# A change to a kernel

A Trainium2 kernel in raw Bass. Each change is traced through the code before it is run; then its result is given, and at the end why.

## The inputs

From the reference program:

~~~python
D_MODEL = 1024
BATCH = 1
SEQ = 1024
DEPTH = 1
GRID_W = 64
WIN_R = 8
WIN_C = 16
NA_HEADS = 8
NA_HEAD_DIM = D_MODEL // 16
NA_WIDTH = NA_HEADS * NA_HEAD_DIM
GLA_HEADS = 4
GLA_DK = D_MODEL // 16
GLA_DV = D_MODEL // 8
GLA_KEY_WIDTH = GLA_HEADS * GLA_DK
GLA_VAL_WIDTH = GLA_HEADS * GLA_DV
GLA_RANK = 16
GLA_TAU = 16.0
HGRN_HEADS = 4
HGRN_DK = 128
HGRN_DV = D_MODEL // 8
HGRN_KEY_WIDTH = HGRN_HEADS * HGRN_DK
HGRN_VAL_WIDTH = HGRN_HEADS * HGRN_DV
CHUNK = 16
N_BRANCHES = 3
PROJ_SIZES = (NA_WIDTH, NA_WIDTH, NA_WIDTH,
              GLA_KEY_WIDTH, GLA_KEY_WIDTH, GLA_VAL_WIDTH, GLA_VAL_WIDTH, 2 * GLA_RANK,
              HGRN_KEY_WIDTH, 2 * HGRN_KEY_WIDTH, HGRN_VAL_WIDTH, HGRN_VAL_WIDTH,
              N_BRANCHES * D_MODEL)
PROJ_WIDTH = sum(PROJ_SIZES)
FFN_HIDDEN = ((8 * D_MODEL // 3 + 255) // 256) * 256
N_MOD = 6
RMS_EPS = 1e-6
NEG_INF = -1e30
F_FLOOR = 1e-30
kernel_name = 'hybrid_na_gla_hgrn2_encoder'
_drawn_inputs = setup_inputs
def setup_inputs(seed: int = 0) -> dict:
    key = jax.random.key(seed)
    ks = jax.random.split(key, 24)
    nrm = lambda k, shape, scale: jax.random.normal(k, shape, jnp.float32) * scale
    return {
        'x': nrm(ks[0], (BATCH, SEQ, D_MODEL), 1.0),
        'c': nrm(ks[1], (BATCH, D_MODEL), 1.0),
        'w_ada': nrm(ks[2], (DEPTH, D_MODEL, N_MOD * D_MODEL), D_MODEL ** -0.5),
        'b_ada': nrm(ks[3], (DEPTH, N_MOD * D_MODEL), 0.02),
        'norm1_w': 1.0 + nrm(ks[4], (DEPTH, D_MODEL), 0.02),
        'w_in': nrm(ks[5], (DEPTH, D_MODEL, PROJ_WIDTH), D_MODEL ** -0.5),
        'na_rpb': nrm(ks[6], (DEPTH, NA_HEADS, 2 * WIN_R - 1, 2 * WIN_C - 1), 0.1),
        'gla_lr_up': nrm(ks[7], (DEPTH, 2, GLA_RANK, GLA_KEY_WIDTH), GLA_RANK ** -0.5),
        'gla_lr_bias': nrm(ks[8], (DEPTH, 2, GLA_KEY_WIDTH), 0.02),
        'gla_norm_w': 1.0 + nrm(ks[9], (DEPTH, GLA_DV), 0.02),
        'hgrn_lb_logits': nrm(ks[10], (DEPTH, 2 * HGRN_KEY_WIDTH), 1.0),
        'hgrn_norm_w': 1.0 + nrm(ks[11], (DEPTH, HGRN_DV), 0.02),
        'w_proj_na': nrm(ks[12], (DEPTH, NA_WIDTH, D_MODEL), NA_WIDTH ** -0.5),
        'w_proj_gla': nrm(ks[13], (DEPTH, GLA_VAL_WIDTH, D_MODEL), GLA_VAL_WIDTH ** -0.5),
        'w_proj_hgrn': nrm(ks[14], (DEPTH, HGRN_VAL_WIDTH, D_MODEL), HGRN_VAL_WIDTH ** -0.5),
        'w_out': nrm(ks[15], (DEPTH, D_MODEL, D_MODEL), D_MODEL ** -0.5),
        'norm2_w': 1.0 + nrm(ks[16], (DEPTH, D_MODEL), 0.02),
        'w_ffn_gate': nrm(ks[17], (DEPTH, D_MODEL, FFN_HIDDEN), D_MODEL ** -0.5),
        'w_ffn_up': nrm(ks[18], (DEPTH, D_MODEL, FFN_HIDDEN), D_MODEL ** -0.5),
        'w_ffn_down': nrm(ks[19], (DEPTH, FFN_HIDDEN, D_MODEL), FFN_HIDDEN ** -0.5),
        'final_norm_w': 1.0 + nrm(ks[20], (D_MODEL,), 0.02),
    }
def setup_inputs(seed=0):
    import zlib
    import numpy as np
    out = dict(_drawn_inputs(seed))
    spreads = {}
    factors = {'norm1_w': 4.489,
     'na_rpb': 79.175,
     'gla_lr_bias': 22.076,
     'gla_norm_w': 25.45,
     'hgrn_norm_w': 26.31,
     'norm2_w': 17.354,
     'final_norm_w': 24.605}
    for name, (base, spread) in spreads.items():
        noise = np.random.default_rng([zlib.crc32(name.encode()), seed]).standard_normal(out[name].shape)
        drawn = base * np.exp(spread * noise) if base else spread * noise
        out[name] = __import__('jax').numpy.asarray(drawn.astype(out[name].dtype))
    for name, factor in factors.items():
        out[name] = (out[name] * factor).astype(out[name].dtype)
    return out
~~~

## The kernel

This version passes the check below. Parts that the changes do not touch are left out, as marked.

~~~python
import concourse.bass as bass
from concourse import mybir
from contextlib import ExitStack
F32 = mybir.dt.float32
F32R = mybir.dt.float32r
U8 = mybir.dt.uint8
ACT = mybir.ActivationFunctionType
ALU = mybir.AluOpType
P = 128
D_MODEL = 1024
T = 1024
KD = 8
HALF = 512
NC = 8
LEVELS = [64, 32, 16, 8, 4, 2, 1]
NQ = 2 * len(LEVELS)
NADA = 16
EPS = 1e-6
F_FLOOR = 1e-30
LN_SPLIT = 2.0 ** -50
KF = 11
NEG_INF = -1e30
PC_C, PC_BADA, PC_N1, PC_N2, PC_NF, PC_GN, PC_HN, PC_LB, PC_ZB = 0, 8, 56, 64, 72, 80, 81, 82, 90
NPRM = 94
TRIPS = dict(pre=1, hgrn_in=1, hgrn=3, hgrn_last=1, gla=2, na=4, mid=1, merge=4, mid2=1, out=4, n2=1, up0=11, dn0=4, up1=11, dn1=4, fin=1)
TILES = dict(pre=2, hgrn_in=4, hgrn=8, hgrn_last=8, gla=8, na=4, merge=6, out=2, up0=2, dn0=2, up1=2, dn1=2)
PLAN = {
# ... lines 28 to 30 left out
    "gram_free1": (1, dict(hgrn=9, gla=18)),
    "misc_done": (0, dict(hgrn=6, gla=10, na=1)),
    "misc_free": (1, dict(hgrn=6, gla=10, na=1)),
    "dve_own": (0, dict(pre=37, hgrn=56, gla=50, na=27, merge=2, mid2=1, n2=10)),
    "act_own": (0, dict(pre=4, hgrn=23, gla=22, n2=1, fin=1)),
    "param_ready": (0, dict(pre=1)),
    "sig_ready": (0, dict(hgrn=4, gla=2)),
    "ln_in": (0, dict(hgrn=2, gla=2)),
    "ln_out": (0, dict(hgrn=2, gla=2)),
    "diff_ready": (0, dict(hgrn=2 + NQ, gla=2 + NQ)),
    "exp_ready": (0, dict(hgrn=2 + NQ, gla=2 + NQ)),
    "ksum_ready": (0, dict(hgrn=1)),
    "kdec_ready": (0, dict(hgrn=2, gla=2)),
# ... lines 44 to 83 left out
TALLY = {}
def trunk(nc, cvec, prm, masks, cmat, cmask, xt, w_ada, w_lr, w_in, w_proj, w_out, w_up, w_dn, lup, rpb, out):
# ... lines 86 to 88 left out
        for st in TRIPS:
# ... lines 90 to 92 left out
    with ctx:
        sems = {k: ctx.enter_context(nc.semaphore(k)) for k in PLAN if k != "tile"}
        sem = lambda name: ctx.enter_context(nc.semaphore(name))
# ... lines 96 to 107 left out
        pool_step, dve_step = sem("pool_step"), sem("dve_step")
        lr_ld = sem("lr_ld")
        cmask_ld = sem("cmask_ld")
        class Pass:
            def __init__(self, e, stage, i=0):
                self.e, self.st, self.i, self.n = e, stage, i, {}
            def at(self, name, n):
                return base[name][self.st] + PLAN[name][1].get(self.st, 0) * self.i + n
            def up(self, name):
                self.n[name] = self.n.get(name, 0) + 1
                return sems[name]
            def wait(self, name, n):
                v = self.at(name, n)
                if isinstance(v, int) and v <= 0:
                    return
                self.e.wait_ge(sems[name], v)
            def wait_dma(self, name, n):
                v = self.at(name, n) * 16
                if isinstance(v, int) and v <= 0:
                    return
                self.e.wait_ge(sems[name], v)
            def tile(self, j):
                return self.at("tile", j)
            def tile_half(self, j):
                b, k = base["tile"][self.st], TILES[self.st]
                return b // 2 + (k // 2) * self.i + j // 2
            def wait_evac(self, j):
                self.e.wait_ge(tile_free[j % 2], self.tile_half(j) + 1)
            def wait_tile(self, j):
                self.e.wait_ge(tile_done, self.tile(j) + 1)
            def free_tile(self, ins, j):
                ins.then_inc(tile_free[j % 2], 1)
                self.wait_evac(j)
            def own(self, ins, name):
                ins.then_inc(self.up(name), 1)
                self.e.wait_ge(sems[name], self.at(name, self.n[name]))
            def free(self, ins, name, use):
                ins.then_inc(sems[name], 1)
                self.e.wait_ge(sems[name], self.at(name, use + 1))
            def end(self):
                for k, v in self.n.items():
                    TALLY[(k, self.st)] = v
        start = -(-nc.sbuf_base // 32) * 32
        fence = ctx.enter_context(nc.sbuf_tensor("fence", [P, (nc.sbuf_usable_end - start) // 4 - 16], F32))
        del fence
        place = [start]
        def at(name, offset, shape, dt=F32):
            return nc.alloc_sbuf_tensor_at(name, shape, dt, offset=offset)
        def sb(name, shape, dt=F32):
            n = 1 if dt == U8 else 4
            for k in shape[1:]:
                n *= k
            place[0] += -(-n // 32) * 32
            return at(name, place[0] - -(-n // 32) * 32, shape, dt)
        WR = sb("WR", [P, 2, 2, KF, P], F32R)
        RAW = sb("RAW", [P, 2, KF, P])
        hs_at = place[0]
        HS = sb("HS", [P, 16, T], F32R)
        H2 = at("H2", hs_at, [P, 16, T])
        z_at = place[0]
        ZT = sb("ZT", [P, 26, T])
        BIG = at("BIG", z_at, [P, 24, T], F32R)
        px_at = z_at + 22 * T * 4
        PX = at("PX", px_at, [P, 2, NC, P + 1])
        CB = at("CB", px_at + 2 * NC * (P + 1) * 4, [P, T])
        LR = at("LR", px_at + (2 * NC * (P + 1) + T) * 4, [32, T])
        sb("rest_of_LR", [P, 16])
        PRM = sb("PRM", [P, NPRM])
        MOD = sb("MOD", [P, 48])
        SCL = sb("SCL", [P, 2, KD])
        MT = sb("MT", [P, 8])
        LB = sb("LB", [P, 2, 8])
        EP = sb("EP", [P, 2])
        MASK = sb("MASK", [P, len(LEVELS), P], U8)
        CM = sb("CM", [P, 2, P])
        LUP = sb("LUP", [32, 2, P])
        AN = sb("AN", [P, 2, NC])
        SM = sb("SM", [P, 16])
        MASKF = at("MASKF", hs_at + 10 * T * 4, [P, len(LEVELS), P])
        ONES, IDENT = CM[:, 0, :], CM[:, 1, :]
        zt = lambda k: ZT[:, k, :]
        PD = [ctx.enter_context(nc.psum_tensor(f"PD{j}", [P, T], F32)) for j in range(2)]
        PG = ctx.enter_context(nc.psum_tensor("PG", [P, T], F32))
        PM = ctx.enter_context(nc.psum_tensor("PM", [P, T], F32))
        gates_dr = nc.dram_tensor("gates_scratch", [24, P, T], F32).ap()
        o_dr = nc.dram_tensor("o_scratch", [12, P, T], F32).ap()
        y_dr = nc.dram_tensor("y_scratch", [8, P, T], F32).ap()
        lr_dr = nc.dram_tensor("lr_scratch", [32, T], F32).ap()
        bias_dr = nc.dram_tensor("bias_scratch", [8, P, 14 * 64], F32).ap()
        Q, K0, K1, F0, F1, V, G = range(7)
        XB = [7, 8, 9, 10]
        A0, VT0, KT0, KT1, QD0, QD1, S0, S1, GB = 11, 12, 13, 14, 15, 16, 17, 18, 19
        QRAW = KT0
        gV = [K1, V]
        gG = [G, 19]
        gA = [A0, 20]
        gVT = [VT0, 21]
        def blocks(ap, s):
            return ap.rearrange("p (b t) -> p b t", t=2 * s)
        def px_view(d, s):
            lo = 1 - d
            nb = P // (2 * s)
            v = PX[:, d, :, lo:lo + P].rearrange("p c (b t) -> p c b t", t=2 * s)
            r = PX[:, d, :, s:s + 2 * s * (nb - 1) + 1:2 * s] if nb > 1 else PX[:, d, :, s:s + 1]
            r = r.rearrange("p c (b o) -> p c b o", o=1).to_broadcast([P, NC, nb, 2 * s])
            return v, r
        def px_last(d):
            return PX[:, d, :, P:P + 1].to_broadcast([P, NC, P])
        NQT, NK, NV, NVT, NGB, NW = 0, 1, 2, 3, 11, 14
        NS = at("NS", z_at + 4 * T * 4, [P, 3, 5 * P])
        NPT = at("NPT", z_at + 6 * T * 4, [P, 2, 5 * P])
        NTR = at("NTR", z_at + 7424 * 4, [P, 2, 14 * 64])
        NTI = at("NTI", z_at + 9216 * 4, [P, 2, 5 * P])
        NCM = at("NCM", z_at + 10496 * 4, [P, 64 + 5 * P])
        def na_step(k):
            t = k % 8
            us = range(0, 4) if t < 2 else range(4, 8) if t > 5 else range(t - 2, t + 3)
            return k // 8, t, list(us)
# ... lines 226 to 228 left out
        def _(sp):
            sp.dma_start(PRM[:, :], prm).then_inc(const_ld, 16)
            sp.dma_start(CM[:, :, :], cmat).then_inc(const_ld, 16)
            sp.dma_start(MASKF[:, :, :], masks).then_inc(const_ld, 16)
            sp.dma_start(CB[:, :], cvec.to_broadcast([P, T])).then_inc(const_ld, 16)
            for k in range(4):
                sp.dma_start(ZT[:, 4 * k:4 * k + 4, :], w_ada[:, 4 * k:4 * k + 4, :]).then_inc(ada_pre[k], 16)
# ... lines 236 to 238 left out
            def load(c, j, src):
                sp.wait_ge(w_ready, c.tile(j) - 1)
                sp.dma_start(RAW[:, j % 2, 0:src.shape[2], :], src.rearrange("n p k m -> p (n k) m")
                             ).then_inc(w_raw[j % 2], 16)
            for st in ("hgrn_in", "hgrn", "hgrn_last", "gla", "na"):
                per, first = TILES[st], base["tile"][st] - TILES["pre"]
                with sp.Fori(0, TRIPS[st]) as i:
                    c = Pass(sp, st, i)
                    for j in range(per):
                        load(c, j, w_in[bass.ds(i * per + (first + j), 1)])
                        if st == "na" and j == 1:
                            c.wait("mod_ready", 0)
                            c.wait_evac(0)
                            for a in range(2):
                                sp.dma_start(ZT[:, NW + 4 * a:NW + 4 * a + 4, :],
                                             w_ada[:, bass.ds(i * 8 + (NADA + 4 * a), 4), :]).then_inc(sems[f"ada_ld{a}"], 16)
            for st, src, per in (("merge", w_proj, 6), ("out", w_out, 2), ("up0", w_up[0], 2), ("dn0", w_dn[0], 2),
                                 ("up1", w_up[1], 2), ("dn1", w_dn[1], 2)):
# ... lines 257 to 261 left out
        def _(pool):
            pool.sem_inc(w_raw[0], 16)
            for h in range(8):
                for r in range(2):
                    src = bass.AP(rpb.tensor, h * 15 * P + (1 - r) * P + 63, [[P, 14], [-1, 64], [1, 64]])
                    dst = bass.AP(bias_dr.tensor, (h * P + 64 * r) * 896, [[64, 14], [896, 64], [1, 64]])
                    pool.dma_start(dst, src).then_inc(rpb_st, 16)
            def split(slot, kt, n, half, inc):
                pool.wait_ge(w_raw[slot], 16 * (half + 1))
                if not (isinstance(n, int) and n - 1 <= 0):
                    pool.wait_ge(tile_done, n - 1)
                pool.sem_inc(pool_step, 1)
                raw, hi, lo = RAW[:, slot, 0:kt, :], WR[:, slot, 0, 0:kt, :], WR[:, slot, 1, 0:kt, :]
                pool.tensor_copy(hi, raw).then_inc(w_hi, inc)
                pool.wait_ge(w_hi, n + 1)
                pool.tensor_tensor(lo, raw, hi.bitcast(F32), ALU.subtract).then_inc(w_ready, inc)
# ... lines 278 to 285 left out
        def _(pe):
            def dense(c, j, kt, mov, lo_at, each=None):
                pe.wait_ge(w_ready, c.tile(j) + 1)
# ... lines 289 to 299 left out
            def sum_squares(c, src):
                for ct in range(KD):
                    c.wait("sq_ready", ct + 1)
                    for h in range(2):
                        last = pe.matmul(PG[:, h * HALF:(h + 1) * HALF], ONES, src(ct)[:, h * HALF:(h + 1) * HALF],
                                         start=(ct == 0), stop=(ct == KD - 1))
                    last.then_inc(c.up("sq_used"), 1)
            def total(c, acc):
                for h in range(2):
                    last = pe.matmul(PG[:, h * HALF:(h + 1) * HALF], ONES, acc[:, h * HALF:(h + 1) * HALF],
                                     start=True, stop=True)
                last.then_inc(c.up("sum_done"), 1)
# ... lines 312 to 324 left out
            def turn(c, src, use):
                c.wait("misc_free", use)
                for n in range(NC):
                    last = pe.transpose(PM[:, n * P:(n + 1) * P], src[:, n * P:(n + 1) * P], IDENT)
                last.then_inc(c.up("misc_done"), 1)
            def gram(c, use, lhs, rhs, rows):
                for h in range(2):
                    c.wait(f"gram_free{h}", use)
                    for n in range(4 * h, 4 * h + 4):
                        last = pe.matmul(PG[:, n * P:(n + 1) * P], lhs[rows, n * P:(n + 1) * P],
                                         rhs[rows, n * P:(n + 1) * P], start=True, stop=True)
                    last.then_inc(c.up("gram_done"), 1)
            def level(c, use, l, rows):
                s = LEVELS[l]
                xf, xb = zt(XB[2 * l % 4])[rows, :], zt(XB[2 * l % 4 + 1])[rows, :]
                for h in range(2):
                    c.wait(f"gram_free{h}", use)
                    for n in range(4 * h, 4 * h + 4):
                        cols = slice(n * P, (n + 1) * P)
                        to = blocks(PG[:, cols], s)
                        pe.matmul(to[:, :, s:], xf[:, cols], blocks(xf[:, cols], s)[:, :, s:], start=True, stop=True)
                        last = pe.matmul(to[:, :, 0:s], xb[:, cols], blocks(xb[:, cols], s)[:, :, 0:s],
                                         start=True, stop=True)
                    last.then_inc(c.up("gram_done"), 1)
            def states(c, use, d, heads):
                c.wait("misc_free", use)
                KT = zt(KT0 + d)
                for n in (range(0, 7) if d == 0 else range(1, 8)):
                    for m, (rows, vt) in enumerate(heads):
                        last = pe.matmul(PM[rows, n * P:(n + 1) * P], KT[:, n * P + rows.start:n * P + rows.stop],
                                         zt(vt)[:, n * P:(n + 1) * P], start=True, stop=True)
                last.then_inc(c.up("misc_done"), 1)
            def outputs(c, use, rows, vt, a):
                c.wait("misc_free", use)
                for n in range(NC):
                    cols = slice(n * P, (n + 1) * P)
                    terms = [(zt(vt)[:, cols], zt(a)[:, cols])]
                    if n > 0:
                        terms.append((zt(S0)[rows, cols], zt(QD0)[rows, cols]))
                    if n < NC - 1:
                        terms.append((zt(S1)[rows, cols], zt(QD1)[rows, cols]))
                    for m, (l, r) in enumerate(terms):
                        last = pe.matmul(PM[:, cols], l, r, start=(m == 0), stop=(m == len(terms) - 1))
                last.then_inc(c.up("misc_done"), 1)
            def head_sums(c, use, nth, sq):
                c.wait("osq_ready", nth + 1)
                for h in range(2):
                    c.wait(f"gram_free{h}", use)
                    pe.matmul(PG[:, h * HALF:(h + 1) * HALF], ONES, zt(sq)[:, h * HALF:(h + 1) * HALF],
                              start=True, stop=True).then_inc(c.up("gram_done"), 1)
            ALL = slice(0, P)
            c = Pass(pe, "hgrn_in")
# ... lines 377 to 379 left out
            def hgrn_head(c):
                c.wait_evac(-1)
                turn(c, zt(V), 0)
                dense(c, 0, KD, HS, KD)
                dense(c, 1, KD, HS, KD)
                for d in range(2):
                    c.wait("kdec_ready", d + 1)
                    turn(c, zt(F0 + d), 1 + d)
                c.wait("misc_free", 3)
                for d in range(2):
                    states(c, 3 + d, d, [(ALL, VT0)])
                c.wait("ksum_ready", 1)
                gram(c, 0, zt(V), zt(Q), ALL)
                for l in range(len(LEVELS)):
                    c.wait("x_ready", 2 * l + 2)
                    level(c, 1 + l, l, ALL)
                    if l < 6:
                        dense(c, 2 + l, KD, HS, KD)
                c.wait("attn_ready", 1)
                outputs(c, 5, ALL, VT0, A0)
                head_sums(c, 8, 0, A0)
                c.end()
# ... lines 402 to 404 left out
            ROWS = [slice(0, 64), slice(64, 128)]
            with pe.Fori(0, TRIPS["gla"]) as i:
# ... lines 407 to 409 left out
                for d in range(2):
                    c.wait("misc_free", d)
                    for h in range(2):
                        last = pe.matmul(PM[:, h * HALF:(h + 1) * HALF], LUP[:, d, :], LR[:, h * HALF:(h + 1) * HALF],
                                         start=True, stop=True)
                    last.then_inc(c.up("misc_done"), 1)
                for j in range(4):
                    dense(c, j, KD, HS, KD)
                for hh in range(2):
                    c.wait_evac(2 + hh)
                    turn(c, zt(gV[hh]), 2 + hh)
                dense(c, 4, KD, HS, KD)
# ... lines 422 to 424 left out
                c.wait("misc_free", 6)
                for d in range(2):
                    states(c, 6 + d, d, list(zip(ROWS, gVT)))
                for hh in range(2):
                    gram(c, hh, zt(K0), zt(Q), ROWS[hh])
                for l in range(len(LEVELS)):
                    c.wait("x_ready", 2 * l + 2)
                    for hh in range(2):
# ... lines 433 to 435 left out
                for hh in range(2):
                    c.wait("attn_ready", hh + 1)
                    outputs(c, 8 + hh, ROWS[hh], gVT[hh], gA[hh])
                    head_sums(c, 16 + hh, hh, XB[2 + hh])
                c.end()
            with pe.Fori(0, TRIPS["na"]) as i:
# ... lines 442 to 449 left out
                c.wait_evac(3)
                c.wait("gram_free0", 0)
                c.wait("gram_free1", 0)
                for k in range(19):
                    if k < 16:
# ... lines 455 to 458 left out
                        for lo in range(0, n, HALF):
                            hi = min(n, lo + HALF)
                            last = pe.matmul(PD[k % 2][:, lo:hi], zt(NQT)[rows, t * P:(t + 1) * P],
                                             zt(NK)[rows, us[0] * P + lo:us[0] * P + hi], start=True, stop=True)
                        last.then_inc(c.up("s_done"), 1)
                    if 2 <= k <= 17:
                        c.wait("p_norm", k - 1)
# ... lines 466 to 506 left out
        def _(act):
            act.sem_inc(sems["gram_free0"], 1)
            act.sem_inc(sems["gram_free1"], 1)
            act.sem_inc(sems["misc_free"], 1)
            act.sem_inc(sems["mod_ready"], 1)
# ... lines 512 to 515 left out
            A = act.activation
            def squares(c, src, dst, first_free=True):
                for ct in range(KD):
                    if ct >= 2:
                        c.wait("sq_used", ct - 1)
                    c.own(A(dst(ct), src(ct), ACT.Square), "sq_ready")
            def rstd(c, dst, ps, width, name):
                c.own(A(dst, ps, ACT.Ln, bias=EP[:, 0:1], scale=1.0 / width), "act_own")
                c.own(A(dst, dst, ACT.Exp, scale=-0.5), name)
# ... lines 525 to 539 left out
            act.dma_start(lr_dr, zt(0)[0:32, :]).then_inc(lr_st, 16)
            act.wait_ge(lr_st, 16)
            c.end()
            def evac_turned(c, dst, use, nth):
                c.wait("misc_done", nth)
                c.free(A(dst, PM[:, :], ACT.Copy), "misc_free", use)
            def decays(c, d):
                c.wait("diff_ready", d + 1)
                x, lo = zt(XB[d]), 1 - d
                dst = zt(QD0) if d == 0 else zt(F1)
                c.own(A(chunked(dst), PX[:, d, :, lo:lo + P], ACT.Exp), "act_own")
                c.own(A(AN[:, d, :], PX[:, d, :, P], ACT.Exp), "act_own")
                c.own(A(x, x, ACT.Exp, scale=-1.0), "exp_ready")
            def level_exp(c, q):
                s = LEVELS[q // 2]
                c.wait("diff_ready", 2 + q + 1)
                x = blocks(zt(XB[q % 4]), s)
                c.own(A(x[:, :, 0:s], x[:, :, 0:s], ACT.Exp, scale=-1.0), "act_own")
                c.own(A(x[:, :, s:], x[:, :, s:], ACT.Exp), "exp_ready")
            def store_gate(c, j, m, row, gb):
                c.wait_tile(j)
                c.wait_dma(f"gate_st{m}", c.n.get(f"gate_st{m}", 0))
                c.free_tile(A(zt(gb), PD[j % 2][:, :], ACT.Sigmoid), j)
                act.dma_start(gates_dr[bass.ds(row, 1)].rearrange("n p t -> (n p) t"), zt(gb)
                              ).then_inc(c.up(f"gate_st{m}"), 16)
            def head_out(c, use, nth, ob, sq, rb, gu):
                c.wait("misc_done", use + 1)
                c.free(A(zt(ob), PM[:, :], ACT.Copy), "misc_free", use)
                c.own(A(zt(sq), zt(ob), ACT.Square), "osq_ready")
                c.wait("gram_done", 2 * gu + 2)
                c.own(A(zt(rb), PG[:, :], ACT.Ln, bias=EP[:, 0:1], scale=1.0 / P), "act_own")
                act.sem_inc(sems["gram_free0"], 1)
                act.sem_inc(sems["gram_free1"], 1)
                c.own(A(zt(rb), zt(rb), ACT.Exp, scale=-0.5), "orstd_ready")
            def store_o(c, nth, row, ob):
                c.wait("o_ready", nth + 1)
                act.dma_start(o_dr[bass.ds(row, 1)].rearrange("n p t -> (n p) t"), zt(ob)).then_inc(c.up("o_st"), 16)
            def raw_tile(c, j, dst):
                c.wait_tile(j)
                c.free_tile(A(zt(dst), PD[j % 2][:, :], ACT.Copy), j)
            def hgrn_head(c, i, fill):
                c.own(A(zt(Q), zt(QRAW), ACT.Sigmoid), "sig_ready")
                for d in range(2):
                    c.own(A(zt(K0 + d), zt(F0 + d), ACT.Sigmoid, scale=-1.0), "act_own")
                    c.own(A(zt(F0 + d), zt(F0 + d), ACT.Sigmoid), "sig_ready")
                for d in range(2):
                    c.wait("ln_in", d + 1)
                    c.own(A(zt(XB[2 * d]), zt(XB[2 * d]), ACT.Ln), "act_own")
                    c.own(A(zt(XB[2 * d + 1]), zt(XB[2 * d + 1]), ACT.Ln), "ln_out")
                evac_turned(c, zt(VT0), 0, 1)
                for d in range(2):
                    decays(c, d)
                c.wait_tile(0)
                c.own(A(zt(G), PD[0][:, :], ACT.Sigmoid), "sig_ready")
                store_gate(c, 1, 0, i * 3, GB)
                c.wait_dma("o_st", 0)
                for d in range(2):
                    evac_turned(c, zt(KT0 + d), 1 + d, 2 + d)
                for h in range(2):
                    c.wait("gram_done", h + 1)
                    c.free(A(zt(A0)[:, h * HALF:(h + 1) * HALF], PG[:, h * HALF:(h + 1) * HALF], ACT.Copy), f"gram_free{h}", 0)
                for q in range(NQ):
                    level_exp(c, q)
                    if q >= 5 and q % 2:
                        fill(c, q // 2)
                fill(c, 7)
                head_out(c, 5, 0, KT1, A0, S0, 8)
                store_o(c, 0, i, KT1)
                c.end()
            c = Pass(act, "hgrn_in")
            for j, dst in enumerate((QRAW, F0, F1, V)):
                raw_tile(c, j, dst)
            c.end()
            with act.Fori(0, TRIPS["hgrn"]) as i:
                hgrn_head(Pass(act, "hgrn", i), i, lambda c, j: store_gate(c, j, j - 1, c.i * 3 + (j - 1), GB + j - 1) if j < 4
                          else raw_tile(c, j, (QRAW, F0, F1, V)[j - 4]))
            hgrn_head(Pass(act, "hgrn_last"), 3, lambda c, j: store_gate(c, j, (j - 1) % 3, 9 + (j - 1), GB + (j - 1) % 3))
            act.dma_start(LR[:, :], lr_dr).then_inc(lr_ld, 16)
            for m in range(3):
                Pass(act, "gla").wait_dma(f"gate_st{m}", 0)
            Pass(act, "gla").wait_dma("o_st", 0)
            with act.Fori(0, TRIPS["gla"]) as i:
# ... lines 622 to 631 left out
                for d in range(2):
                    c.wait("ln_in", d + 1)
                    x = zt(XB[d])
                    c.own(A(x, x, ACT.Exp, scale=-1.0), "act_own")
                    c.own(A(x, x, ACT.Ln, bias=EP[:, 1:2]), "ln_out")
                for hh in range(2):
                    c.wait_dma(f"gate_st{hh}", 0)
                    c.wait_tile(2 + hh)
                    c.free_tile(A(zt(gV[hh]), PD[hh][:, :], ACT.Copy), 2 + hh)
                for hh in range(2):
# ... lines 642 to 648 left out
                for hh in range(2):
                    for h in range(2):
                        c.wait("gram_done", 2 * hh + h + 1)
                        c.free(A(zt(gA[hh])[:, h * HALF:(h + 1) * HALF], PG[:, h * HALF:(h + 1) * HALF], ACT.Copy, scale=2.0),
                               f"gram_free{h}", hh)
# ... lines 654 to 783 left out
        def _(dve):
            tt, ts, stt = dve.tensor_tensor, dve.tensor_scalar, dve.scalar_tensor_tensor
            def scaled_split(c, x, a, b, ct):
                c.wait("hi_ready", ct + 1)
                c.own(ts(x, x, a, b, ALU.mult, ALU.add), "dve_own")
                c.own(tt(HS[:, KD + ct, :], x, HS[:, ct, :].bitcast(F32), ALU.subtract), "lo_ready")
# ... lines 790 to 812 left out
            def norm(c, first, rb, w, s):
                c.wait("rstd_ready", 1)
                for ct in range(KD + 1):
                    if ct < KD:
                        c.own(tt(zt(first + ct), zt(first + ct), rb, ALU.mult), "norm_ready")
                    if ct > 0:
                        scaled_split(c, zt(first + ct - 1), SCL[:, s, ct - 1:ct], MOD[:, w + ct - 1:w + ct], ct - 1)
# ... lines 820 to 823 left out
            def cumulate(c, d):
                for n in range(NC):
                    ins = dve.tensor_tensor_scan(PX[:, d, n, 1:P + 1], ONES, zt(F0 + d)[:, n * P:(n + 1) * P], 0.0,
                                                 ALU.mult, ALU.add)
                    c.own(ins, "dve_own")
                lo = 1 - d
                c.own(tt(chunked(zt(XB[d])), PX[:, d, :, lo:lo + P], px_last(d), ALU.subtract), "diff_ready")
            def decayed(c, k0, k1):
                c.wait("exp_ready", 1)
                c.own(tt(zt(F0), zt(k0), zt(XB[0]), ALU.mult), "kdec_ready")
                c.own(tt(zt(QD0), zt(QD0), zt(Q), ALU.mult), "dve_own")
                c.wait("exp_ready", 2)
                c.own(tt(zt(F1), zt(k1), zt(F1), ALU.mult), "kdec_ready")
                c.own(tt(zt(QD1), zt(Q), zt(XB[1]), ALU.mult), "dve_own")
            def level_diff(c, q):
                s, d = LEVELS[q // 2], q % 2
                v, r = px_view(d, s)
                o = zt(XB[q % 4]).rearrange("p (c b t) -> p c b t", c=NC, t=2 * s)
                c.own(tt(o, v, r, ALU.subtract), "diff_ready")
            def level_products(c, q, k0, k1):
                s, d = LEVELS[q // 2], q % 2
                c.wait("exp_ready", 2 + q + 1)
                x = blocks(zt(XB[q % 4]), s)
                a, b = (k0, Q) if d == 0 else (Q, k1)
                c.own(tt(x[:, :, 0:s], x[:, :, 0:s], blocks(zt(a), s)[:, :, 0:s], ALU.mult), "dve_own")
                c.own(tt(x[:, :, s:], x[:, :, s:], blocks(zt(b), s)[:, :, s:], ALU.mult), "x_ready")
            def level_select(c, l, a, use):
                for h in range(2):
                    c.wait("gram_done", 2 * use + h + 1)
                    dve.sem_inc(dve_step, 1)
                    ins = dve.copy_predicated(chunked(zt(a)[:, h * HALF:(h + 1) * HALF]),
                                              MASK[:, l:l + 1, :].to_broadcast([P, 4, P]),
                                              chunked(PG[:, h * HALF:(h + 1) * HALF]))
                    c.free(ins, f"gram_free{h}", use)
            def carry(c, use, d):
                c.wait("misc_done", use + 1)
                S = chunked(zt(S0 + d))
                ps = chunked(PM[:, :])
                order = list(range(0, 7)) if d == 0 else list(range(7, 0, -1))
                for m, n in enumerate(order):
                    to = S[:, n + 1 if d == 0 else n - 1, :]
                    if m == 0:
                        ins = dve.tensor_copy(to, ps[:, n, :])
                    else:
                        ins = stt(to, S[:, n, :], AN[:, d, n:n + 1], ps[:, n, :], ALU.mult, ALU.add)
                    if m == len(order) - 1:
                        c.free(ins, "misc_free", use)
                    else:
                        c.own(ins, "dve_own")
            def finish_head(c, nth, ob, rb, g, w):
                c.wait("orstd_ready", nth + 1)
                c.own(stt(zt(ob), zt(ob), PRM[:, w:w + 1], zt(rb), ALU.mult, ALU.mult), "dve_own")
                c.own(tt(zt(ob), zt(ob), zt(g), ALU.mult), "o_ready")
            def hgrn_head(c, i):
                own = lambda ins: c.own(ins, "dve_own")
                c.wait("sig_ready", 1)
                own(tt(zt(Q), zt(Q), zt(QRAW), ALU.mult))
                for d in range(2):
                    c.wait("sig_ready", 2 + d)
                    f, k, x0, x1 = zt(F0 + d), zt(K0 + d), zt(XB[2 * d]), zt(XB[2 * d + 1])
                    lbc, oml = LB[:, 0, bass.ds(i + 4 * d, 1)], LB[:, 1, bass.ds(i + 4 * d, 1)]
                    own(ts(f, f, oml, lbc, ALU.mult, ALU.add))
                    own(ts(k, k, oml, None, ALU.mult))
                    own(ts(x0, f, LN_SPLIT, None, ALU.max))
                    own(ts(x1, f, 1.0 / LN_SPLIT, F_FLOOR / LN_SPLIT, ALU.mult, ALU.max))
                    c.own(ts(x1, x1, 1.0, None, ALU.min), "ln_in")
                for d in range(2):
                    c.wait("ln_out", d + 1)
                    own(tt(zt(F0 + d), zt(XB[2 * d]), zt(XB[2 * d + 1]), ALU.add))
                    cumulate(c, d)
                decayed(c, K0, K1)
                c.wait("sig_ready", 4)
                c.free_tile(tt(zt(G), zt(G), PD[0][:, :], ALU.mult), 0)
                level_diff(c, 0)
                level_diff(c, 1)
                c.wait("misc_done", 1)
                c.own(tt(zt(V), zt(K0), zt(K1), ALU.add), "ksum_ready")
                carry(c, 3, 0)
                carry(c, 4, 1)
                c.wait("gram_free0", 1)
                c.wait("gram_free1", 1)
                for q in range(NQ):
                    level_products(c, q, K0, K1)
                    if q + 2 < NQ:
                        if q >= 2:
                            c.wait("gram_done", 2 * (q // 2 + 1))
                        level_diff(c, q + 2)
                    if q % 2 and q > 1:
                        level_select(c, q // 2 - 1, A0, q // 2)
                level_select(c, NQ // 2 - 1, A0, NQ // 2)
                c.own(dve.memset(SM[:, 15:16], 0.0), "attn_ready")
                finish_head(c, 0, KT1, S0, G, PC_HN)
                c.end()
            with dve.Fori(0, TRIPS["hgrn"]) as i:
                hgrn_head(Pass(dve, "hgrn", i), i)
            hgrn_head(Pass(dve, "hgrn_last"), 3)
            with dve.Fori(0, TRIPS["gla"]) as i:
                c = Pass(dve, "gla", i)
                own = lambda ins: c.own(ins, "dve_own")
# ... lines 923 to 926 left out
                for d in range(2):
                    c.wait("ln_out", d + 1)
                    f = zt(F0 + d)
                    own(stt(f, f, 0.0, zt(XB[d]), ALU.min, ALU.subtract))
# ... lines 931 to 934 left out
                decayed(c, K0, K0)
                c.wait("sig_ready", 1)
                c.free_tile(tt(zt(gG[0]), zt(gG[0]), PD[0][:, :], ALU.mult), 4)
                level_diff(c, 0)
                level_diff(c, 1)
                carry(c, 6, 0)
                carry(c, 7, 1)
                c.wait("gram_free0", 2)
                c.wait("gram_free1", 2)
                for q in range(NQ + 2):
                    if q < NQ:
# ... lines 946 to 954 left out
                    if q == 7:
                        c.wait("sig_ready", 2)
                        c.free_tile(tt(zt(gG[1]), zt(gG[1]), PD[1][:, :], ALU.mult), 5)
                for hh in range(2):
# ... lines 959 to 963 left out
            with dve.Fori(0, TRIPS["na"]) as i:
# ... lines 965 to 969 left out
                own(tt(tr, tr, cm, ALU.add))
                for e in range(2):
                    own(tt(NTI[:, e, :], NTR[:, e, P:6 * P], NCM[:, 64:64 + 5 * P], ALU.add))
                for t in range(8):
                    if t % 4 == 0:
                        c.wait_dma(f"ada_ld{t // 4}", 1)
                    own(dve.tensor_tensor_reduce(zt(NW + t), zt(NW + t), CB[:, :], 1.0, 0.0, ALU.mult, ALU.add, MT[:, t:t + 1]))
                c.own(tt(MOD[:, bass.ds(i * 8 + NADA, 8)], MT[:, :], PRM[:, bass.ds(i * 8 + (PC_BADA + NADA), 8)], ALU.add),
                      "mod_ready")
                for k in range(17):
                    if k < 16:
                        head, t, us = na_step(k)
# ... lines 982 to 991 left out
                        c.wait("p_exp", k)
                        own(dve.reciprocal(SM[:, 12 + m:13 + m], SM[:, 8 + m:9 + m]))
                        c.own(ts(p, p, SM[:, 12 + m:13 + m], None, ALU.mult), "p_norm")
                c.end()
            c = Pass(dve, "mid")
            for n in range(12):
                at = 8 * (n // 4) + n % 4
# ... lines 999 to 1018 left out
            def add_square(c, j, sq, acc):
                c.wait("sq_ready", j + 1)
                c.own(tt(acc, acc, sq, ALU.add), "acc_ready")
# ... lines 1022 to 1069 left out
_NAMES = ["x", "c", "w_ada", "b_ada", "norm1_w", "w_in", "na_rpb", "gla_lr_up", "gla_lr_bias", "gla_norm_w",
          "hgrn_lb_logits", "hgrn_norm_w", "w_proj_na", "w_proj_gla", "w_proj_hgrn", "w_out", "norm2_w",
          "w_ffn_gate", "w_ffn_up", "w_ffn_down", "final_norm_w"]
def kernel(**inputs):
# ... lines 1074 to 1088 left out
    w_lr = pieces(w_lr)[0]
    order = []
    gate = [5664 + (2 - g % 3) * D_MODEL + (g // 3) * P for g in range(24)]
    head = [[3104 + P * h, 3616 + P * h, 4128 + P * h, 4640 + P * h] for h in range(4)]
    order += head[0]
    for h in range(4):
        order += [5152 + P * h] + (gate[3 * h:3 * h + 3] + head[h + 1] if h < 3 else gate[9:16])
# ... lines 1096 to 1129 left out
    for name, v in (("c", a["c"]), ("prm", prm), ("masks", masks), ("cmat", cmat), ("cmask", cmask), ("xt", xt), ("w_ada", w_ada),
# ... lines 1131 to 1134 left out
        args.append(nc.dram_tensor(f"in_{name}_dram", v.shape, _mybir.dt.from_np(v.dtype), kind="ExternalInput").ap())
    args.append(nc.dram_tensor("out_0_dram", (KD, P, T), _mybir.dt.float32, kind="ExternalOutput").ap())
# ... lines 1137 to 1141 left out
~~~

## The check

Each version is built for the chip and then run in the instruction-level simulator with its race detector on. The run must end, and the outputs must be finite and agree with the reference within bounds. A version can fail by a data race, a semaphore race, a deadlock, NaN or inf, wrong values, a read of memory that it has not written, or a refusal by the build. The simulator fills memory that was never written with NaN and refuses most reads of bytes that still belong to an earlier tile.

## Change 1, to the kernel above

~~~diff
--- before.py
+++ after.py
@@ -31,13 +31,14 @@
     "gram_free1": (1, dict(hgrn=9, gla=18)),
     "misc_done": (0, dict(hgrn=6, gla=10, na=1)),
     "misc_free": (1, dict(hgrn=6, gla=10, na=1)),
-    "dve_own": (0, dict(pre=37, hgrn=56, gla=50, na=27, merge=2, mid2=1, n2=10)),
-    "act_own": (0, dict(pre=4, hgrn=23, gla=22, n2=1, fin=1)),
+    "dve_own": (0, dict(pre=37, hgrn_in=26, hgrn=56, hgrn_last=30, gla=50, na=27, merge=2, mid2=1, n2=10)),
+    "act_own": (0, dict(pre=4, hgrn_in=4, hgrn=23, hgrn_last=19, gla=22, n2=1, fin=1)),
     "param_ready": (0, dict(pre=1)),
-    "sig_ready": (0, dict(hgrn=4, gla=2)),
-    "ln_in": (0, dict(hgrn=2, gla=2)),
-    "ln_out": (0, dict(hgrn=2, gla=2)),
-    "diff_ready": (0, dict(hgrn=2 + NQ, gla=2 + NQ)),
+    "sig_ready": (0, dict(hgrn=2, gla=2)),
+    "f_ready": (0, dict(hgrn_in=2, hgrn=2, hgrn_last=0)),
+    "ln_in": (0, dict(hgrn_in=2, hgrn=2, hgrn_last=0, gla=2)),
+    "ln_out": (0, dict(hgrn_in=2, hgrn=2, hgrn_last=0, gla=2)),
+    "diff_ready": (0, dict(hgrn_in=2, hgrn=NQ + 2, hgrn_last=NQ, gla=2 + NQ)),
     "exp_ready": (0, dict(hgrn=2 + NQ, gla=2 + NQ)),
     "ksum_ready": (0, dict(hgrn=1)),
     "kdec_ready": (0, dict(hgrn=2, gla=2)),
@@ -197,6 +198,7 @@
         Q, K0, K1, F0, F1, V, G = range(7)
         XB = [7, 8, 9, 10]
         A0, VT0, KT0, KT1, QD0, QD1, S0, S1, GB = 11, 12, 13, 14, 15, 16, 17, 18, 19
+        LNX = KT1
         QRAW = KT0
         gV = [K1, V]
         gG = [G, 19]
@@ -246,7 +248,7 @@
                     c = Pass(sp, st, i)
                     for j in range(per):
                         load(c, j, w_in[bass.ds(i * per + (first + j), 1)])
-                        if st == "na" and j == 1:
+                        if st == "na" and j == 3:
                             c.wait("mod_ready", 0)
                             c.wait_evac(0)
                             for a in range(2):
@@ -386,10 +388,10 @@
                     c.wait("kdec_ready", d + 1)
                     turn(c, zt(F0 + d), 1 + d)
                 c.wait("misc_free", 3)
-                for d in range(2):
-                    states(c, 3 + d, d, [(ALL, VT0)])
+                states(c, 3, 0, [(ALL, VT0)])
                 c.wait("ksum_ready", 1)
                 gram(c, 0, zt(V), zt(Q), ALL)
+                states(c, 4, 1, [(ALL, VT0)])
                 for l in range(len(LEVELS)):
                     c.wait("x_ready", 2 * l + 2)
                     level(c, 1 + l, l, ALL)
@@ -425,8 +427,7 @@
                 c.wait("misc_free", 6)
                 for d in range(2):
                     states(c, 6 + d, d, list(zip(ROWS, gVT)))
-                for hh in range(2):
-                    gram(c, hh, zt(K0), zt(Q), ROWS[hh])
+                    gram(c, d, zt(K0), zt(Q), ROWS[d])
                 for l in range(len(LEVELS)):
                     c.wait("x_ready", 2 * l + 2)
                     for hh in range(2):
@@ -540,11 +541,12 @@
             act.dma_start(lr_dr, zt(0)[0:32, :]).then_inc(lr_st, 16)
             act.wait_ge(lr_st, 16)
             c.end()
+            EARLY = dict(hgrn=-2, hgrn_last=-2, gla=0)
             def evac_turned(c, dst, use, nth):
                 c.wait("misc_done", nth)
                 c.free(A(dst, PM[:, :], ACT.Copy), "misc_free", use)
             def decays(c, d):
-                c.wait("diff_ready", d + 1)
+                c.wait("diff_ready", EARLY[c.st] + d + 1)
                 x, lo = zt(XB[d]), 1 - d
                 dst = zt(QD0) if d == 0 else zt(F1)
                 c.own(A(chunked(dst), PX[:, d, :, lo:lo + P], ACT.Exp), "act_own")
@@ -552,7 +554,7 @@
                 c.own(A(x, x, ACT.Exp, scale=-1.0), "exp_ready")
             def level_exp(c, q):
                 s = LEVELS[q // 2]
-                c.wait("diff_ready", 2 + q + 1)
+                c.wait("diff_ready", EARLY[c.st] + 2 + q + 1)
                 x = blocks(zt(XB[q % 4]), s)
                 c.own(A(x[:, :, 0:s], x[:, :, 0:s], ACT.Exp, scale=-1.0), "act_own")
                 c.own(A(x[:, :, s:], x[:, :, s:], ACT.Exp), "exp_ready")
@@ -579,13 +581,6 @@
                 c.free_tile(A(zt(dst), PD[j % 2][:, :], ACT.Copy), j)
             def hgrn_head(c, i, fill):
                 c.own(A(zt(Q), zt(QRAW), ACT.Sigmoid), "sig_ready")
-                for d in range(2):
-                    c.own(A(zt(K0 + d), zt(F0 + d), ACT.Sigmoid, scale=-1.0), "act_own")
-                    c.own(A(zt(F0 + d), zt(F0 + d), ACT.Sigmoid), "sig_ready")
-                for d in range(2):
-                    c.wait("ln_in", d + 1)
-                    c.own(A(zt(XB[2 * d]), zt(XB[2 * d]), ACT.Ln), "act_own")
-                    c.own(A(zt(XB[2 * d + 1]), zt(XB[2 * d + 1]), ACT.Ln), "ln_out")
                 evac_turned(c, zt(VT0), 0, 1)
                 for d in range(2):
                     decays(c, d)
@@ -606,13 +601,36 @@
                 head_out(c, 5, 0, KT1, A0, S0, 8)
                 store_o(c, 0, i, KT1)
                 c.end()
+            def decay_tile(c, j, d):
+                c.wait_tile(j)
+                c.own(A(zt(GB + d), PD[j % 2][:, :], ACT.Sigmoid, scale=-1.0), "act_own")
+                c.free_tile(A(zt(F0 + d), PD[j % 2][:, :], ACT.Sigmoid), j)
+                act.sem_inc(c.up("f_ready"), 1)
+            def decay_ln(c, d):
+                c.wait("ln_in", d + 1)
+                c.own(A(zt(F0 + d), zt(F0 + d), ACT.Ln), "act_own")
+                c.own(A(zt(LNX), zt(LNX), ACT.Ln), "ln_out")
+            def fill_head(c, j):
+                if j < 4:
+                    store_gate(c, j, j - 1, c.i * 3 + (j - 1), GB + j - 1)
+                elif j < 6:
+                    if j == 5:
+                        decay_ln(c, 0)
+                    c.wait_dma(f"gate_st{j - 4}", 1)
+                    decay_tile(c, j, j - 4)
+                else:
+                    if j == 6:
+                        decay_ln(c, 1)
+                    raw_tile(c, j, (QRAW, V)[j - 6])
             c = Pass(act, "hgrn_in")
-            for j, dst in enumerate((QRAW, F0, F1, V)):
-                raw_tile(c, j, dst)
+            for d in range(2):
+                decay_tile(c, d, d)
+                decay_ln(c, d)
+            raw_tile(c, 2, QRAW)
+            raw_tile(c, 3, V)
             c.end()
             with act.Fori(0, TRIPS["hgrn"]) as i:
-                hgrn_head(Pass(act, "hgrn", i), i, lambda c, j: store_gate(c, j, j - 1, c.i * 3 + (j - 1), GB + j - 1) if j < 4
-                          else raw_tile(c, j, (QRAW, F0, F1, V)[j - 4]))
+                hgrn_head(Pass(act, "hgrn", i), i, fill_head)
             hgrn_head(Pass(act, "hgrn_last"), 3, lambda c, j: store_gate(c, j, (j - 1) % 3, 9 + (j - 1), GB + (j - 1) % 3))
             act.dma_start(LR[:, :], lr_dr).then_inc(lr_ld, 16)
             for m in range(3):
@@ -874,49 +892,69 @@
                 c.wait("orstd_ready", nth + 1)
                 c.own(stt(zt(ob), zt(ob), PRM[:, w:w + 1], zt(rb), ALU.mult, ALU.mult), "dve_own")
                 c.own(tt(zt(ob), zt(ob), zt(g), ALU.mult), "o_ready")
-            def hgrn_head(c, i):
-                own = lambda ins: c.own(ins, "dve_own")
+            def decay_in(c, d, head):
+                f, x = zt(F0 + d), zt(LNX)
+                c.wait("f_ready", d + 1)
+                c.own(ts(f, f, LB[:, 1, bass.ds(head + 4 * d, 1)], LB[:, 0, bass.ds(head + 4 * d, 1)], ALU.mult, ALU.add), "dve_own")
+                c.own(ts(x, f, 1.0 / LN_SPLIT, F_FLOOR / LN_SPLIT, ALU.mult, ALU.max), "dve_own")
+                c.own(ts(x, x, 1.0, None, ALU.min), "dve_own")
+                c.own(ts(f, f, LN_SPLIT, None, ALU.max), "ln_in")
+            def decay_out(c, d):
+                c.wait("ln_out", d + 1)
+                c.own(tt(zt(F0 + d), zt(F0 + d), zt(LNX), ALU.add), "dve_own")
+            def keys(c, head):
+                for d in range(2):
+                    c.own(ts(zt(K0 + d), zt(GB + d), LB[:, 1, bass.ds(head + 4 * d, 1)], None, ALU.mult), "dve_own")
+            def hgrn_head(c, i, last):
                 c.wait("sig_ready", 1)
-                own(tt(zt(Q), zt(Q), zt(QRAW), ALU.mult))
-                for d in range(2):
-                    c.wait("sig_ready", 2 + d)
-                    f, k, x0, x1 = zt(F0 + d), zt(K0 + d), zt(XB[2 * d]), zt(XB[2 * d + 1])
-                    lbc, oml = LB[:, 0, bass.ds(i + 4 * d, 1)], LB[:, 1, bass.ds(i + 4 * d, 1)]
-                    own(ts(f, f, oml, lbc, ALU.mult, ALU.add))
-                    own(ts(k, k, oml, None, ALU.mult))
-                    own(ts(x0, f, LN_SPLIT, None, ALU.max))
-                    own(ts(x1, f, 1.0 / LN_SPLIT, F_FLOOR / LN_SPLIT, ALU.mult, ALU.max))
-                    c.own(ts(x1, x1, 1.0, None, ALU.min), "ln_in")
-                for d in range(2):
-                    c.wait("ln_out", d + 1)
-                    own(tt(zt(F0 + d), zt(XB[2 * d]), zt(XB[2 * d + 1]), ALU.add))
-                    cumulate(c, d)
+                c.own(tt(zt(Q), zt(Q), zt(QRAW), ALU.mult), "dve_own")
                 decayed(c, K0, K1)
-                c.wait("sig_ready", 4)
-                c.free_tile(tt(zt(G), zt(G), PD[0][:, :], ALU.mult), 0)
                 level_diff(c, 0)
                 level_diff(c, 1)
+                c.wait("sig_ready", 2)
+                c.free_tile(tt(zt(G), zt(G), PD[0][:, :], ALU.mult), 0)
                 c.wait("misc_done", 1)
                 c.own(tt(zt(V), zt(K0), zt(K1), ALU.add), "ksum_ready")
                 carry(c, 3, 0)
-                carry(c, 4, 1)
-                c.wait("gram_free0", 1)
-                c.wait("gram_free1", 1)
                 for q in range(NQ):
                     level_products(c, q, K0, K1)
+                    if q == 0:
+                        carry(c, 4, 1)
+                        c.wait("gram_free0", 1)
+                        c.wait("gram_free1", 1)
                     if q + 2 < NQ:
                         if q >= 2:
                             c.wait("gram_done", 2 * (q // 2 + 1))
                         level_diff(c, q + 2)
                     if q % 2 and q > 1:
                         level_select(c, q // 2 - 1, A0, q // 2)
+                    if not last:
+                        if q == 9:
+                            decay_in(c, 0, i + 1)
+                        if q == 11:
+                            decay_out(c, 0)
+                            decay_in(c, 1, i + 1)
+                        if q == 13:
+                            decay_out(c, 1)
+                            keys(c, i + 1)
                 level_select(c, NQ // 2 - 1, A0, NQ // 2)
                 c.own(dve.memset(SM[:, 15:16], 0.0), "attn_ready")
+                if not last:
+                    cumulate(c, 0)
+                    cumulate(c, 1)
                 finish_head(c, 0, KT1, S0, G, PC_HN)
                 c.end()
+            c = Pass(dve, "hgrn_in")
+            for d in range(2):
+                decay_in(c, d, 0)
+                decay_out(c, d)
+            keys(c, 0)
+            cumulate(c, 0)
+            cumulate(c, 1)
+            c.end()
             with dve.Fori(0, TRIPS["hgrn"]) as i:
-                hgrn_head(Pass(dve, "hgrn", i), i)
-            hgrn_head(Pass(dve, "hgrn_last"), 3)
+                hgrn_head(Pass(dve, "hgrn", i), i, False)
+            hgrn_head(Pass(dve, "hgrn_last"), 3, True)
             with dve.Fori(0, TRIPS["gla"]) as i:
                 c = Pass(dve, "gla", i)
                 own = lambda ins: c.own(ins, "dve_own")
@@ -970,12 +1008,6 @@
                 own(tt(tr, tr, cm, ALU.add))
                 for e in range(2):
                     own(tt(NTI[:, e, :], NTR[:, e, P:6 * P], NCM[:, 64:64 + 5 * P], ALU.add))
-                for t in range(8):
-                    if t % 4 == 0:
-                        c.wait_dma(f"ada_ld{t // 4}", 1)
-                    own(dve.tensor_tensor_reduce(zt(NW + t), zt(NW + t), CB[:, :], 1.0, 0.0, ALU.mult, ALU.add, MT[:, t:t + 1]))
-                c.own(tt(MOD[:, bass.ds(i * 8 + NADA, 8)], MT[:, :], PRM[:, bass.ds(i * 8 + (PC_BADA + NADA), 8)], ALU.add),
-                      "mod_ready")
                 for k in range(17):
                     if k < 16:
                         head, t, us = na_step(k)
@@ -992,6 +1024,14 @@
                         c.wait("p_exp", k)
                         own(dve.reciprocal(SM[:, 12 + m:13 + m], SM[:, 8 + m:9 + m]))
                         c.own(ts(p, p, SM[:, 12 + m:13 + m], None, ALU.mult), "p_norm")
+                    if 8 <= k < 16:
+                        t = k - 8
+                        if t % 4 == 0:
+                            c.wait_dma(f"ada_ld{t // 4}", 1)
+                            dve.sem_inc(dve_step, 1)
+                        own(dve.tensor_tensor_reduce(zt(NW + t), zt(NW + t), CB[:, :], 1.0, 0.0, ALU.mult, ALU.add, MT[:, t:t + 1]))
+                c.own(tt(MOD[:, bass.ds(i * 8 + NADA, 8)], MT[:, :], PRM[:, bass.ds(i * 8 + (PC_BADA + NADA), 8)], ALU.add),
+                      "mod_ready")
                 c.end()
             c = Pass(dve, "mid")
             for n in range(12):
@@ -1089,7 +1129,7 @@
     w_lr = pieces(w_lr)[0]
     order = []
     gate = [5664 + (2 - g % 3) * D_MODEL + (g // 3) * P for g in range(24)]
-    head = [[3104 + P * h, 3616 + P * h, 4128 + P * h, 4640 + P * h] for h in range(4)]
+    head = [[3616 + P * h, 4128 + P * h, 3104 + P * h, 4640 + P * h] for h in range(4)]
     order += head[0]
     for h in range(4):
         order += [5152 + P * h] + (gate[3 * h:3 * h + 3] + head[h + 1] if h < 3 else gate[9:16])
~~~

### Trace

1. Hunks in order.
- PLAN: new counts for `dve_own`, `act_own`, `sig_ready`, `ln_in`, `ln_out`, `diff_ready`; new semaphore `f_ready`.
- `LNX = KT1`, ZT slot 14.
- SP, na: the `ada_ld` loads (slots 14..21) move from j=1 to j=3.
- PE hgrn: gram goes between the two `states`. PE gla: gram d follows states d.
- ACT: `EARLY` offsets; the decay sigmoids and Lns leave the head and go to `decay_tile`/`decay_ln`, run in hgrn_in and in fills 4..6. These use slots 19/20 (GB), F0/F1 and LNX.
- DVE: `decay_in`, `decay_out`, `keys` and `cumulate` run for the next head; `carry(c, 4, 1)` moves after product 0.
- DVE na: the eight reduces move to k=8..15, with MOD at the end.
- Host: head columns are reordered.

2. Counts. dve_own in hgrn_in: decay_in 3·2, decay_out 2, keys 2, cumulate 8·2 = 26. In hgrn_last: Q 1, decayed 2, carries 6+6, products 14, finish 1 = 30. In hgrn: 30+26 = 56. act_own in hgrn_in: 2 sigmoids + 2 Lns = 4; hgrn_last: decays 4, exps 14, head_out 1 = 19; hgrn: 23. sig_ready is Q and G = 2. diff_ready is 2, 14+2, 14. All match PLAN. The code that turns PLAN into `base` is left out, including how a stage listed as 0 is read.

3. Does EARLY address the right increments? In hgrn, base is 2. Trip 0: `decays` waits 2-2+1=1 and 2, the hgrn_in cumulates. Level q waits 2-2+2+q+1 = 2+q+1, which is level_diff q. Trip 1 starts at 18, and decays waits 17 and 18, the two cumulates closing trip 0 (level diffs ended at 16). In hgrn_last base is 50, decays waits 49 and 50. gla starts at 64 with EARLY 0 and its own two cumulates. Consistent.

4. Column order. `head` is now 3616, 4128, 3104, 4640, that is F0, F1, Q, V. hgrn_in consumes tiles 0,1 as decays, 2 as QRAW, 3 as V; fills 4,5 are decays, 6 QRAW, 7 V. V stays on an odd tile, so `c.wait_evac(-1)` on `tile_free[1]` still covers it before `turn(c, zt(V), 0)`.

5. Hgrn_in by hand. ACT sigmoids tile 0 into slot 19 and F0, frees PD[0], raises f_ready to 1, waits ln_in 1. DVE runs decay_in(0), raising ln_in; ACT's Lns raise ln_out; DVE adds. `decay_in(1)` rewrites LNX only after `decay_out(0)` read it, with own waits between. Of ACT and DVE, PE's tile 2 needs only the free of tile 0. No cycle. `keys` reads slots 19/20 after f_ready. ACT reached slot 19 after a dense tile, hence after the normalised input in HS was finished. The zeroing of PX column 0 and the computing of LB are in lines left out.

6. Trip of hgrn, q=9..13: can ACT and DVE block each other?
- ACT after exp 9: fill(4), tile 4, issued by PE after level 2; frees PD[0], f_ready 1.
- DVE q=9: product 9, diff 11 and select of level 3 come first, then decay_in(0).
- ACT exp 10 needs diff 10 (made at q=8), exp 11 needs diff 11 (made before decay_in). Fill(5) takes ln_in 1, does the Lns, then tile 5, issued after level 3.
- DVE q=11: product, diff 13, select of level 4, then decay_out(0) on ln_out 1 and decay_in(1) on f_ready 2.
- ACT exps 12 and 13 already have their diffs; fill(6) takes ln_in 2, then tile 6.
- DVE q=13: select of level 5, decay_out(1), keys. Level 5 needs x_ready 12 and gram_free from q=11. PE's dense(7) needs tile 5 freed, done in fill(5) before ln_in 2 is asked.
Nothing circular.

7. Slot 14 has three lives. KT1 is read by `states(c, 4, 1, ...)`; DVE's carry(4) waits misc_done 5 before q=9 writes LNX. The old o store from slot 14 ended before, since ACT waits `c.wait_dma("o_st", 0)` before evacuating KT1. ACT writes `ob` there only after outputs, which wait attn_ready, raised after `decay_out(c, 1)`. Ordered.

8. Slots 19/20: gate stores are reading them by DMA. `c.wait_dma(f"gate_st{j - 4}", 1)` requires this trip's store to land before decay_tile overwrites. The next trip's store_gate writes slot 19 after `decays` waited on the cumulates, which DVE issues after `keys`, each with an own wait. For slot 20 the same diff_ready wait holds. K0/K1 are overwritten at q=13 after product 13 used K1.

9. F0/F1: ACT rewrites them at fills 4 and 5, after evacuating both turns on misc_done. The next decays(1) overwrites F1 after diff_ready of cumulate(1), its last reader. Cumulate rewrites XB[0] and XB[1], the level 6 operands; `level_select(c, NQ // 2 - 1, ...)` waited for both level 6 halves first. QRAW into KT0 waits tile 6, after states(3).

10. Moved carry and gram: could PE wait for DVE in a ring? PE: states(3), ksum, gram, states(4). ksum precedes carry(3) on DVE. states(4) waits misc_free from carry(3). Product 0 waits exp 0, which follows ACT's gram evacuation; gram needs no carry. carry(4) then finds states(4). Level 0 needs x_ready of q=1, later. The gram_free waits still precede the first select at q=3. In gla, states(7) waits carry(6), and nothing before carry(6) asks for gram 1; gram 1's gram_free comes from ACT's evacuation of gram 0.

11. PSUM: the Trainium skill's PSUM page says a bank may not be accessed by two engines at once in one quadrant. decay_tile reads PD twice and frees only with the second, so PE cannot refill early. G's multiply reads PD[0] and frees it itself; PE's tile 2 awaits that.

12. na: pass i loads after mod_ready of pass i-1; all four weight loads are issued before that wait, so PE and ACT can go on. wait_evac(0) remains, so gla's readers of 14..21 are past as before. DVE waits ada_ld at k=8 and k=12; the loads depend only on the previous pass and tile 0. Reduce 7 is done at k=15, before the last p_norm at k=16, so consumers that follow the last head find slots 14..21 idle. MOD comes after MT by own wait. dve_own stays 27.

13. Arithmetic: min(max(f/split, floor/split), 1) and max(f, split) are unchanged; K is sigmoid(-z)·oml of the same head; `head` runs 0..3. New operands are SBUF-to-SBUF on DVE, and PSUM input once on ACT; legal.

14. Forecast: no printed line breaks. The riskiest access is LNX on slot 14, closed by carry(4)'s misc_done wait and by attn_ready; next is slot 19, closed by the gate_st wait. What remains is unseen set-up: `base` and the zero column of PX. A pass is expected.

Verdict before the run: it passes the check (chance of passing: 80 in 100).

### Result

The version passed the check.

## Why change 1 passed

A near version failed with a data race:

~~~text
RaceCondition: Single-core race (core 0)
READ(ZT_53) without proper synchronization with prior op WRITE(ZT_53) which is DVE instruction #110, but this READ is only synchronized with DVE instructions through #109.
Prior Instruction I-6762 : DVE TensorCopy wait:S[misc_done]>=R[DVE_tmp_6759] out=[dt.float32@ZT_53_set+17536:[[26624, 128], [1, 128]]] in=[dt.float32@PM_set:[[1024, 128], [1, 128]]]  update:S[dve_own]++1
[cut]
~~~

From that version to this one:

~~~diff
--- before.py
+++ after.py
@@ -32,6 +32,6 @@
     "misc_done": (0, dict(hgrn=6, gla=10, na=1)),
     "misc_free": (1, dict(hgrn=6, gla=10, na=1)),
-    "dve_own": (0, dict(pre=37, hgrn=56, gla=50, na=27, merge=2, mid2=1, n2=10)),
-    "act_own": (0, dict(pre=4, hgrn=23, gla=22, n2=1, fin=1)),
+    "dve_own": (0, dict(pre=37, hgrn_in=26, hgrn=56, hgrn_last=30, gla=50, na=27, merge=2, mid2=1, n2=10)),
+    "act_own": (0, dict(pre=4, hgrn_in=4, hgrn=23, hgrn_last=19, gla=22, n2=1, fin=1)),
     "param_ready": (0, dict(pre=1)),
     "sig_ready": (0, dict(hgrn=2, gla=2)),
~~~

The easiest thing to break was the self-wait threshold. `own` increments a semaphore and waits for `self.at(name, self.n[name])`, whose base sums the counts that PLAN gives the earlier stages. The new hgrn_in pass makes 26 `dve_own` increments (6 + 2 + 2 + 16), and hgrn_last now makes 30 where an hgrn trip makes 56. The changed `dve_own` entry states both, so the base for hgrn is 37 + 26 = 63.

The near version lacks those entries. How an absent stage is read is left out; with `hgrn_in` taken as zero, the base for hgrn stays 37. In hgrn trip 0 the first copy in `carry` is the fourth `dve_own` of the pass: it raises the counter to 67 but waits for 41, already met. The next `stt` reads `S[:, n, :]` with nothing ordering it after the copy.

The message fits: a DVE TensorCopy from PM, waiting on `misc_done`, writes offset 17536 = 17·1024 + 128, column 128 of S0, and updates `dve_own`; the read is synchronized only through #109. That this is hgrn trip 0 is likely. Q's equally lax wait was covered by the `kdec_ready` wait after it.

The message decides that case. The Trainium skill agrees that DVE's drain does not make a same-engine read-after-write safe without a semaphore.

On a chip. No chip run of this version is shown, and a pass in the simulator leaves that open.

The trace in hindsight. Step 2 decided it: its sums 26, 30, 56, 4, 19 and 23 recount correctly, and 26, 30, 4 and 19 are the entries that the near version lacks; the message turns on the 26. It rested on the left-out building of `base`, as it said.

Step 12 is false in "the loads depend only on the previous pass and tile 0": they follow `load` for j=3, which waits on `w_ready` for `c.tile(j) - 1`. Step 13 is false in "PSUM input once on ACT": `decay_tile` has two activations reading PD, as step 11 says.

The closing step ranked LNX and slot 19 riskiest; the near run broke on the self-waits. The pass settles, for the simulator, the doubts about `base` and the zero column of PX. Step 10's gla part partly rested on left-out ACT lines.

To carry over. When a change moves instructions that use a self-wait semaphore into another stage, recount that semaphore for every stage, since a total that is too low makes later waits pass before the write they guard.
